# A change to a kernel

A Trainium2 kernel in raw Bass for eight cores. Each change is traced through the code before it is run; then its result is given, and at the end why.

## The inputs

From the reference program:

~~~python
D_MODEL = 1024
BATCH = 8
SEQ = 2048
DEPTH = 1
Q_BLOCK = 128
POOL_WIDTH = D_MODEL // 2
POOL_WINDOWS = (2, 4, 8, 16)
N_POOL_GROUPS = len(POOL_WINDOWS)
POOL_GROUP = POOL_WIDTH // N_POOL_GROUPS
SB_HEAD_DIM = 64
SB_HEADS = (D_MODEL // 2) // SB_HEAD_DIM
SB_WIDTH = SB_HEADS * SB_HEAD_DIM
IN_WIDTH = POOL_WIDTH + 3 * SB_WIDTH
N_BRANCHES = 2
D_FF = 4 * D_MODEL
RMS_EPS = 1e-6
def setup_inputs(seed: int = 0) -> dict:
    key = jax.random.key(seed)
    ks = jax.random.split(key, 20)
    f32 = jnp.float32
    nrm = lambda k, shape, fan_in: jax.random.normal(k, shape, f32) * (fan_in ** -0.5)
    gain = lambda k, n: 1.0 + 0.02 * jax.random.normal(k, (n,), f32)
    return {
        "x": jax.random.normal(ks[0], (BATCH, SEQ, D_MODEL), f32),
        "g_pre_mix": gain(ks[1], D_MODEL),
        "w_in": nrm(ks[2], (D_MODEL, IN_WIDTH), D_MODEL),
        "w_pool_mix": nrm(ks[3], (N_POOL_GROUPS, POOL_GROUP, POOL_GROUP), POOL_GROUP),
        "pool_scale": gain(ks[4], POOL_WIDTH),
        "w_br_pool": nrm(ks[5], (POOL_WIDTH, D_MODEL), POOL_WIDTH),
        "w_br_sb": nrm(ks[6], (SB_WIDTH, D_MODEL), SB_WIDTH),
        "w_gate": nrm(ks[7], (D_MODEL, N_BRANCHES * D_MODEL), D_MODEL),
        "b_gate": 0.01 * jax.random.normal(ks[8], (N_BRANCHES * D_MODEL,), f32),
        "w_out": nrm(ks[9], (D_MODEL, D_MODEL), D_MODEL),
        "g_post_mix": gain(ks[10], D_MODEL),
        "g_pre_mlp": gain(ks[11], D_MODEL),
        "w_up": nrm(ks[12], (D_MODEL, D_FF), D_MODEL),
        "w_down": nrm(ks[13], (D_FF, D_MODEL), D_FF),
        "g_post_mlp": gain(ks[14], D_MODEL),
    }
~~~

## The kernel

This version passes the check below. Parts that the changes do not touch are left out, as marked.

~~~python
import numpy as np
import ml_dtypes
from contextlib import ExitStack
import concourse.bass as bass
import concourse.mybir as mybir
from concourse.bass_utils import run_bass_kernel_spmd
F32 = mybir.dt.float32
BF16 = mybir.dt.bfloat16
I32 = mybir.dt.int32
AF = mybir.ActivationFunctionType
ALU = mybir.AluOpType
S = 2048
D = 1024
NT = S // 128
NP = 4
EPS = 1e-6
MAGIC = 1597463007.0
WIN = (2, 4, 8, 16)
NB = 3
UNITS = []
# ... lines 21 to 33 stand in the diff
            UNITS.append(("GA", _p, _dc, 0))
            UNITS.append(("GB", _p, _dc, 0))
        if _p == 0 and _dc in (1, 2):
            _add("PM", _dc - 1, 4)
        if _dc:
            UNITS.append(("BP", _p, _dc - 1, 0))
            UNITS.append(("BS", _p, _dc - 1, 0))
    if _p + 2 < NP:
        _add("T1", _p + 2, 4)
    for _t in range(4):
        _add("O", _p, 2, _t)
    if _p + 2 < NP:
        for _kind in "UQKV":
            _add(_kind, _p + 2, 4)
    _add("T2", _p, 4)
    if _p + 2 < NP:
        _add("PM", _p + 2, 4)
    _add("UP", _p, 32)
    for _half in range(2):
        for _pair in range(2):
            for _j in range(4):
                UNITS.append(("DN", _p, 2 * _pair, 4 * _half + _j))
                UNITS.append(("DN", _p, 2 * _pair + 1, 4 * _half + _j))
AT_U = {u: n for n, u in enumerate(UNITS)}
COST = {"T1": 1.5, "T2": 1.5, "PM": 1, "BP": 4, "BS": 4}
BANK = {}
DONE = {}
ACTS = {}
VECS = {}
# ... lines 63 to 65 left out
for _u in UNITS:
    _kind, _p, _i, _j = _u
    _first, _last = (_j % 4 == 0, _j % 4 == 3) if _kind == "DN" else (True, True)
    if _first:
        BANK[_u] = len(FREED)
        FREED.append(None)
    else:
# ... lines 73 to 79 stand in the diff
            _na += 1
            FREED[BANK[_u]] = ("a", _na)
        if _kind == "UP":
            _nr += 1
    DONE[_u], ACTS[_u], VECS[_u], RELS[_u] = _nd, _na, _nv, _nr
CHUNKS = []
CHUNK_OF = {}
def _chunk(key, units):
# ... lines 88 to 95 stand in the diff
    for _dh in range(2):
        _chunk(("o", _dh), [("O", _p, _dh, t) for t in range(4)])
    if _p + 2 < NP:
        for _c, _kind in enumerate("UQKV"):
            _chunk(("win", _c), [(_kind, _p + 2, i, 0) for i in range(4)])
    for _f in range(8):
        _chunk(("up", _f), [("UP", _p, 4 * _f + i, 0) for i in range(4)])
    for _half in range(2):
        for _j in range(4):
            _chunk(("dn", 4 * _half + _j), [("DN", _p, t, 4 * _half + _j) for t in range(4)])
# ... lines 106 to 120 stand in the diff
        for _q in range(4):
            for _c in range(_p, -1, -1):
                STEPS.append(dict(p=_p, hp=_hp, q=_q, c=_c, diag=_c == _p, c0=128 * _q if _c == _p else 0,
                                  first=_q == 0 and _c == _p, last=_q == 3 and _c == 0, grp=4 * _p + _hp))
NST = len(STEPS)
NSLOT = NST + 4
END_OF = [max(n for n, t in enumerate(STEPS) if t["p"] == p) for p in range(NP)]
# ... lines 128 to 134 stand in the diff
        done = got = 0.0
        for u in range(a, b + 1):
            done += COST.get(UNITS[u][0], 8)
            while n < last and (got + w[n - first]) / share <= done / total + 1e-9:
                got += w[n - first]
                n += 1
            out[u] = n
    for u in range(1, len(UNITS)):
        out[u] = max(out[u], out[u - 1])
    return out
SLOTS = _slots()
for _p in range(NP):
# ... lines 147 to 152 stand in the diff
        return nc.dram_tensor(name, list(shape), dt, kind="ExternalInput").ap()
    x_d = dram_in("x", [S, D])
    w_d = {"win": dram_in("w_in", [4, 128, 4096]), "g": dram_in("w_gb", [8, 128, 3072]), "o": dram_in("w_out", [2, 128, 4096]),
           "up": dram_in("w_up", [8, 128, 4096]), "dn": dram_in("w_down", [8, 128, 4096])}
    wpm_d = dram_in("w_pool_mix", [4, 128, 128])
    gains_d = dram_in("gains", [4, 128, D])
    pscale_d = dram_in("pscale", [128, 4])
    bgate_d = dram_in("bgate", [128, 16])
    invcnt_d = dram_in("invcnt", [128, 64])
# ... lines 162 to 168 stand in the diff
            return es.enter_context(nc.sbuf_tensor(name, list(shape), dt))
        def sem(name):
            return es.enter_context(nc.semaphore(name))
        KT_ = sb("KT", [128, 8192], BF16)
        VV_ = sb("VV", [128, 8192], BF16)
        QT_ = sb("QT", [128, 4096], BF16)
        HT_ = sb("HT", [128, 8192], BF16)
        OT_ = sb("OT", [128, 4096], BF16)
        YP_ = sb("YP", [128, 4096], BF16)
        ATB = sb("ATB", [128, 16384], BF16)
        H2_ = sb("H2", [128, 4096], BF16)
        WS = sb("WS", [128, 16384], BF16)
        RR_ = sb("RR", [128, 2052], F32)
        AA_ = sb("AA", [128, 3072], BF16)
        AS_ = sb("AS", [128, 2048], BF16)
        MSK = sb("MSK", [128, 512], F32)
        GN = sb("GN", [128, 4096], F32)
        X1 = sb("X1", [128, 4096], F32)
        HB = sb("HB", [128, 2048], BF16)
        JK = sb("JK", [128, 1024], BF16)
        IDN = sb("IDN", [128, 128], BF16)
        WPM = sb("WPM", [128, 512], BF16)
        PSC = sb("PSC", [128, 4], F32)
# ... lines 192 to 198 stand in the diff
        PD = [es.enter_context(nc.psum_tensor("pd%d" % i, [128, 512], F32)) for i in range(NB)]
        KT = KT_[:].rearrange("p (c t) -> p c t", c=4)
        VV = VV_[:].rearrange("p (t e) -> p t e", t=16)
        QT = [QT_[:, i * 2048:(i + 1) * 2048].rearrange("p (c t) -> p c t", c=4) for i in range(2)]
        HT = [HT_[:, i * 4096:(i + 1) * 4096].rearrange("p (k t) -> p k t", k=8) for i in range(2)]
        OT = [OT_[:, i * 2048:(i + 1) * 2048].rearrange("p (c t) -> p c t", c=4) for i in range(2)]
        YP = [YP_[:, i * 2048:(i + 1) * 2048].rearrange("p (c t) -> p c t", c=4) for i in range(2)]
# ... lines 206 to 217 left out
        OS = [ATf[:, 2048 + t * 1024:3072 + t * 1024] for t in range(4)]
        FFS = [H2f[:, t * 512:(t + 1) * 512] for t in range(4)]
        G1, G2, G3, G4 = [GN[:, i * 1024:(i + 1) * 1024] for i in range(4)]
        def x1(t):
            return X1[:, t * 1024:(t + 1) * 1024]
# ... lines 223 to 227 left out
            return ATB[:, 2048:4096] if p == 1 else ATB[:, 0:2048]
        def upool(p, i):
            if p == 1:
                return X1[:, i * 528:(i + 1) * 528]
            return ATf[:, 6144 + i * 528:6672 + i * 528] if i < 3 else H2f[:, (i - 3) * 528:(i - 2) * 528]
        def bank(u):
# ... lines 234 to 240 stand in the diff
            base = (CHUNK_OF[u] % 4) * 4096 + b * 128
            return WS[:, base:base + n]
        s_idn, s_msk, s_icn, s_psc, s_bgt, s_wpm = sem("idn"), sem("msk"), sem("icn"), sem("psc"), sem("bgt"), sem("wpm")
        s_gain = [sem("gain%d" % i) for i in range(4)]
        s_x = [sem("xin%d" % i) for i in range(NT)]
# ... lines 246 to 263 stand in the diff
            if BANK[u] >= NB:
                kind, n = FREED[BANK[u] - NB]
                e.wait_ge(da if kind == "a" else dv, n)
        def released(e, m):
            kind, p, i, j = CHUNKS[m][1]
            if kind == "DN" and j % 4 < 3:
                e.wait_ge(dnc, 6 * p + 3 * (j // 4) + j % 4 + 1)
# ... lines 271 to 277 stand in the diff
                e.wait_ge(s_v[m % 4], 16 * (m // 4 + 1 - n))
        def tensor(e):
            def attend(n):
                if n < NST:
                    t = STEPS[n]
                    p, hp, q, c, c0 = t["p"], t["hp"], t["q"], t["c"], t["c0"]
                    if n == 0 or STEPS[n - 1]["p"] != p:
                        e.wait_ge(da, ACTS[("K", p, 3, 0)])
                    if n:
                        e.wait_ge(sc_d, 2 * n - 1)
                    for hd in range(2):
                        rows = slice(64 * hd, 64 * hd + 64)
                        i = e.matmul(PZ[(2 * n + hd) % 3][:, c0:512], QT[p % 2][rows, hp, q * 128:q * 128 + 128],
                                     KT[rows, hp, c * 512 + c0:c * 512 + 512], start=True, stop=True)
                    i.then_inc(qk_d, 1)
                m = n - 2
                if 0 <= m < NST:
                    t = STEPS[m]
# ... lines 296 to 303 left out
                if 0 <= m < NST:
                    t = STEPS[m]
                    hp, q, c, b0 = t["hp"], t["q"], t["c"], t["c0"] // 128
                    e.wait_ge(ev_d, m + 1)
                    if t["first"] and t["grp"]:
                        e.wait_ge(ot_d, t["grp"])
                    if t["first"] and t["hp"] == 0:
                        e.wait_ge(da, ACTS[("V", t["p"], 3, 0)])
                    for b in range(b0, 4):
                        for hd in range(2):
                            i = e.matmul(PO[64 * hd:64 * hd + 64, q * 128:q * 128 + 128],
                                         VV[:, 4 * c + b, (2 * hp + hd) * 64:(2 * hp + hd) * 64 + 64],
                                         AS[m % 2][:, hd, b * 128:b * 128 + 128], start=t["first"] and b == b0,
# ... lines 317 to 323 stand in the diff
                    freed(e, u)
                if u in CHUNK_OF and OPENS[CHUNK_OF[u]] == u:
                    landed(e, CHUNK_OF[u])
                if kind in ("T1", "T2"):
                    e.wait_ge(hb1 if kind == "T1" else hb6, 4 * p + a + 1)
                    for k in range(8):
                        i = e.transpose(bank(u).bitcast(BF16)[:, k * 128:(k + 1) * 128], HBS[a % 2][:, k * 128:(k + 1) * 128], IDN[:])
                elif kind in ("Q", "K", "U"):
                    e.wait_ge(da, ACTS[("T1", p, 3, 0)])
                    for k in range(8):
                        i = e.matmul(bank(u), wblk(u, 4 * k + a), HT[p % 2][:, k, :], start=k == 0, stop=k == 7)
                elif kind == "V":
# ... lines 336 to 341 stand in the diff
                    for k in range(8):
                        i = e.matmul(bank(u), wblk(u, (0 if kind == "GA" else 8) + k), HT[p % 2][:, k, :], start=k == 0, stop=k == 7)
                elif kind in ("BP", "BS"):
                    src = YP[p % 2] if kind == "BP" else OT[p % 2]
                    if a == 0 and kind == "BP":
                        e.wait_ge(da, ACTS[("PM", p, 3, 0)])
                    elif a == 0:
                        e.wait_ge(ot_d, 4 * p + 4)
                    for k in range(4):
                        i = e.matmul(bank(u), wblk(u, (16 if kind == "BP" else 20) + k), src[:, k, :], start=k == 0, stop=k == 3)
                elif kind == "O":
                    for k in range(8):
                        if a == 0 and j == 0 and k in (0, 6, 7):
                            e.wait_ge(mt_d, 8 * p + max(6, k + 1))
                        i = e.matmul(bank(u), MT[:, k, j * 128:(j + 1) * 128], wblk(u, 4 * k, 512), start=k == 0, stop=k == 7)
                elif kind == "UP":
                    if a == 0:
                        e.wait_ge(da, ACTS[("T2", p, 3, 0)])
                    for k in range(8):
                        i = e.matmul(bank(u), wblk(u, 8 * (a % 4) + k), H2[:, k, :], start=k == 0, stop=k == 7)
                else:
                    if j < 4 and a == 0:
                        e.wait_ge(dv, VECS[("UP", p, 8 * j + 7, 0)])
                    for f in range(8):
                        i = e.matmul(bank(u), AT[:, 8 * (j % 4) + f, a * 128:(a + 1) * 128], wblk(u, 4 * f, 512),
                                     start=j % 4 == 0 and f == 0, stop=j % 4 == 3 and f == 7)
                if kind != "DN" or j % 4 == 3:
                    i.then_inc(dmm, 1)
                elif a == 3:
                    i.then_inc(dnc, 1)
                for k in range(SLOTS[n - 1] if n else 0, SLOTS[n]):
                    attend(k)
        def scalar(e):
# ... lines 375 to 381 stand in the diff
            def square_x1(p, t):
# ... lines 383 to 388 stand in the diff
                    for hd in range(2):
                        z = PZ[(2 * n + hd) % 3][:, c0:512]
                        e.activation(z, z, AF.Sigmoid, scale=-1.0).then_inc(sg_d, 1)
                m = n - 2
                if 0 <= m < NST:
                    c0 = STEPS[m]["c0"]
                    e.wait_ge(tr_d, m + 1)
# ... lines 396 to 419 stand in the diff
                    dst = HT[p % 2] if kind == "T1" else H2
                    if kind == "T2" and a == 0 and p + 2 < NP:
                        e.wait_ge(plt, 4 * p + 12)
                    e.activation(dst[:, :, a * 128:(a + 1) * 128], bank(u).bitcast(BF16).rearrange("p (k t) -> p k t", k=8),
                                 AF.Copy).then_inc(da, 1)
                elif kind == "Q":
                    e.activation(QT[p % 2][:, a, :], bank(u), AF.Copy, scale=0.125).then_inc(da, 1)
                elif kind == "K":
                    e.activation(KT[:, a, p * 512:(p + 1) * 512], bank(u), AF.Copy).then_inc(da, 1)
                elif kind == "V":
                    e.activation(VV[:, 4 * p + a, :], bank(u), AF.Copy).then_inc(da, 1)
                elif kind == "U":
                    if a == 0:
                        e.wait_ge(hb1, 8 if p < 2 else 4 * p + 4)
                    e.activation(upool(p, a)[:, 0:512], bank(u), AF.Copy).then_inc(da, 1)
                elif kind == "PM":
# ... lines 436 to 449 stand in the diff
                elif kind == "UP":
                    if a >= 2:
                        e.wait_ge(dv, VECS[("UP", p, a - 2, 0)])
                    e.activation(HALF[a % 2], bank(u), AF.Relu).then_inc(rel, 1)
                elif kind == "DN" and j == 3:
                    e.activation(FFS[a], bank(u), AF.Copy).then_inc(da, 1)
                    e.wait_ge(da, ACTS[u])
                    square(("da", 4 * p + a), FFS[a], st(MSA, 4 * p + a), JK[:, 0:512])
                elif kind == "DN" and j == 7:
                    square(("db", 4 * p + a), bank(u), st(MSB, 4 * p + a), JK[:, 0:512])
                for k in range(SLOTS[n - 1] if n else 0, SLOTS[n]):
                    attend(k)
        def vector(e):
            k = 0
            def chain(i):
                nonlocal k
# ... lines 466 to 484 stand in the diff
            def norm_x1(p, t):
                if t >= 2:
# ... lines 487 to 540 stand in the diff
                        e.wait_ge(sc_d, 2 * n)
                    for hd in range(2):
                        e.wait_ge(sg_d, 2 * n + hd + 1)
                        e.tensor_tensor_scan(out=r[:, hd, c0 + 1:513], data0=PZ[(2 * n + hd) % 3][:, c0:512],
                                             data1=MSK[:, 0:512 - c0], initial=1.0 if t["diag"] else prev[:, hd, 512:513],
                                             op0=ALU.mult, op1=ALU.max if t["diag"] else ALU.bypass).then_inc(sc_d, 1)
# ... lines 547 to 562 stand in the diff
                    e.wait_ge(da, ACTS[("GA" if b == 0 else "GB", p, a, 0)])
                    if a >= 2:
                        e.wait_ge(mt_d, 8 * p + a - 1)
                    e.tensor_tensor(out=PRD[a % 2][b], in0=bank(u), in1=SIG[a % 2][b], op=ALU.mult).then_inc(dv, 1)
# ... lines 567 to 583 stand in the diff
                    e.wait_ge(dmm, DONE[u])
                    e.wait_ge(rel, RELS[u])
                    e.tensor_tensor(out=AT[:, a, :], in0=bank(u), in1=HALF[a % 2], op=ALU.mult).then_inc(dv, 1)
                elif kind == "DN" and j == 7:
# ... lines 588 to 595 stand in the diff
                                           op1=ALU.mult).then_inc(dv, 1)
                    e.scalar_tensor_tensor(out=FFS[a], in0=FFS[a], scalar=st(RD, i), in1=G4[:, 0:512], op0=ALU.mult,
                                           op1=ALU.mult).then_inc(dfa, 1)
                for m in range(SLOTS[n - 1] if n else 0, SLOTS[n]):
                    attend(m)
        def pool(e):
            def cast(m):
# ... lines 603 to 610 stand in the diff
                if n >= 2:
                    e.wait_ge(su_d, n - 1)
                if t["diag"]:
                    e.memset(RR[n % 2][:, :, t["c0"]:t["c0"] + 1], 1.0).then_inc(rc_d, 1)
                else:
                    e.tensor_copy(RR[n % 2][:, :, 0:1], RR[(n - 1) % 2][:, :, 512:513]).then_inc(rc_d, 1)
            def attend(n):
                if n < NST:
                    r, c0 = RR[n % 2], STEPS[n]["c0"]
                    e.wait_ge(sc_d, 2 * n + 2)
                    if n + 1 < NST:
                        first_column(n + 1)
                    if n >= 3:
                        e.wait_ge(tr_d, n - 2)
                    e.wait_ge(rc_d, n + 1)
# ... lines 626 to 646 stand in the diff
                    e.wait_ge(dfa, 4 * p + a + 1)
                    e.tensor_tensor(out=x1(a)[:, 0:512], in0=FFS[a], in1=x1(a)[:, 0:512], op=ALU.add).then_inc(fin, 1)
                for k in range(SLOTS[n - 1] if n else 0, SLOTS[n]):
                    attend(k)
                if u in CHUNK_OF and CHUNKS[CHUNK_OF[u]][1] == u:
# ... lines 652 to 671 stand in the diff
                p = last[1]
                if kind == "g" and i == 4 and p + 2 < NP:
                    if p == 0:
                        e.wait_ge(plt, 8)
                    else:
                        e.wait_ge(dmm, DONE[("DN", p - 1, 3, 7)])
                        e.wait_ge(fin, 8 * p)
                    for t in range(4):
                        load_x(4 * p + 8 + t)
                if kind == "g" and i == 5 and p:
                    for t in range(4):
                        e.wait_ge(fin, 8 * p - 6 + 2 * t)
                        e.dma_start(out=out_d[(4 * p - 4 + t) * 128:(4 * p - 3 + t) * 128, :], in_=x1(t)).then_inc(s_out, 16)
                if kind == "g" and i == 7:
                    if p == 0:
                        for b in range(1, 4):
                            e.dma_start(out=GN[:, b * 1024:(b + 1) * 1024], in_=gains_d[b]).then_inc(s_gain[b], 16)
                    else:
                        e.wait_ge(s_out, 64 * p)
# ... lines 691 to 707 stand in the diff
            e.wait_ge(s_out, 16 * NT)
        with nc.Block() as block:
            block.tensor(tensor)
            block.scalar(scalar)
            block.vector(vector)
# ... lines 713 to 716 left out
def _consts():
# ... lines 718 to 724 left out
    for g, w in enumerate(WIN):
# ... lines 726 to 728 left out
def _turn(a):
    return np.ascontiguousarray(a.reshape(NP, 512, D)[:, ::-1].reshape(S, D))
# ... lines 731 to 733 left out
def kernel(x, g_pre_mix, w_in, w_pool_mix, pool_scale, w_br_pool, w_br_sb, w_gate, b_gate,
# ... lines 735 to 742 left out
    gains = np.stack([np.broadcast_to(f(g)[None, :], (128, D)) for g in
                      (g_pre_mix, g_post_mix, g_pre_mlp, g_post_mlp)]).copy()
# ... lines 745 to 749 left out
    up = f(w_up).reshape(8, 128, 8, 4, 128).transpose(2, 1, 3, 0, 4).reshape(8, 128, 4096)
    down = f(w_down).reshape(4, 8, 128, 2, 512).transpose(3, 0, 2, 1, 4).reshape(8, 128, 4096)
    shared = {
        "w_in": _columns(f(w_in), 4), "w_gb": np.ascontiguousarray(w_gb), "w_out": _columns(f(w_out), 2),
        "w_up": np.ascontiguousarray(up), "w_down": np.ascontiguousarray(down), "w_pool_mix": f(w_pool_mix),
# ... lines 755 to 760 left out
~~~

## The check

Each version is built for the chip and then run in the instruction-level simulator with its race detector on. The run must end, and the outputs must be finite and agree with the reference within bounds. A version can fail by a data race, a semaphore race, a deadlock, NaN or inf, wrong values, a read of memory that it has not written, or a refusal by the build. The simulator fills memory that was never written with NaN and refuses most reads of bytes that still belong to an earlier tile.

## Change 1, to the kernel above

~~~diff
--- before.py
+++ after.py
@@ -21,13 +21,11 @@
 def _add(kind, p, n, j=0):
     for i in range(n):
         UNITS.append((kind, p, i, j))
-_add("T1", 0, 4)
-_add("Q", 0, 4)
-_add("T1", 1, 4)
-_add("Q", 1, 4)
-for _kind in "VKU":
-    _add(_kind, 0, 4)
-    _add(_kind, 1, 4)
+for _p in range(2):
+    for _kind in ("T1", "Q", "K", "V"):
+        _add(_kind, _p, 4)
+for _p in range(2):
+    _add("U", _p, 4)
 for _p in range(NP):
     for _dc in range(9):
         if _dc < 8:
@@ -73,7 +71,7 @@
         BANK[_u] = BANK[(_kind, _p, _i, _j - 1)]
     if _last:
         _nd += 1
-        if _kind in ("BP", "BS", "UP") or (_kind == "DN" and _j == 7):
+        if _kind in ("BP", "BS", "UP", "O") or (_kind == "DN" and _j == 7):
             _nv += 1
             FREED[BANK[_u]] = ("v", _nv)
         else:
@@ -88,8 +86,8 @@
     for u in units:
         CHUNK_OF[u] = len(CHUNKS)
     CHUNKS.append((key, units[-1]))
-for _c, _kind in enumerate("QVKU"):
-    _chunk(("win", (1, 3, 2, 0)[_c]), [(_kind, p, i, 0) for p in range(2) for i in range(4)])
+for _c, _kind in enumerate("QKVU"):
+    _chunk(("win", (1, 2, 3, 0)[_c]), [(_kind, p, i, 0) for p in range(2) for i in range(4)])
 for _p in range(NP):
     for _dc in range(8):
         _chunk(("g", _dc), [(k, _p, _dc, 0) for k in ("GA", "GB", "BP", "BS")])
@@ -106,15 +104,19 @@
 FIRST_USE = {}
 for _m, (_key, _u) in enumerate(CHUNKS):
     FIRST_USE.setdefault(_key, _m)
-SCRATCH = {k: i for i, k in enumerate(sorted(FIRST_USE, key=lambda k: FIRST_USE[k]))}
 OPENS = {}
 for _u in UNITS:
     if _u in CHUNK_OF:
         OPENS.setdefault(CHUNK_OF[_u], _u)
 def is_cast(m):
-    return FIRST_USE[CHUNKS[m][0]] == m
-def stores_before(m):
+    return FIRST_USE[CHUNKS[m][0]] == m and CHUNKS[m][0][0] in ("win", "g", "o")
+def casts(m):
     return sum(1 for i in range(m % 4, m + 1, 4) if is_cast(i))
+COPIES = [("win", c) for c in range(4)] + [("up", f) for f in range(8)] + [("dn", j) for j in range(8)]
+COPIES += [("g", dc) for dc in range(8)] + [("o", dh) for dh in range(2)]
+COPY_AT = [(k, p, i, 0) for k, p in (("Q", 1), ("K", 1), ("V", 1), ("U", 0), ("U", 1)) for i in (0, 2)]
+COPY_AT += [("BS", 0, 6, 0), ("BS", 0, 7, 0)] + [(k, 2, i, 0) for k in "UQKV" for i in (0, 2)]
+COPY_AT += [("UP", 0, 2 * i, 0) for i in range(10)]
 STEPS = []
 for _p in range(NP):
     for _hp in range(4):
@@ -128,7 +130,7 @@
 def _slots():
     out = [0] * len(UNITS)
     n = 0
-    for lo, hi, first, last in ((("K", 0, 3, 0), ("GB", 0, 1, 0), 0, 21), (("GA", 0, 2, 0), ("DN", 2, 3, 6), 21, NSLOT)):
+    for lo, hi, first, last in ((("V", 0, 0, 0), ("GB", 0, 1, 0), 0, 21), (("GA", 0, 2, 0), ("DN", 2, 3, 6), 21, NSLOT)):
         a, b = AT_U[lo], AT_U[hi]
         w = [0.3 + (512 - STEPS[k]["c0"]) / 512 if k < NST else 0.5 for k in range(first, last)]
         total, share = sum(COST.get(UNITS[u][0], 8) for u in range(a, b + 1)), sum(w)
@@ -147,6 +149,11 @@
     assert SLOTS[AT_U[("BS", _p, 0, 0)] - 1] >= END_OF[_p] + 5, (_p, SLOTS[AT_U[("BS", _p, 0, 0)] - 1], END_OF[_p])
     if _p > 1:
         assert SLOTS[AT_U[("V", _p, 3, 0)]] <= END_OF[_p - 1] + 1
+POOL_AT = {}
+for _p in range(NP):
+    for _k in range(12):
+        _at = AT_U[("U", _p, 0, 0)] + (4 + _k // 2 + 2 * _p if _p < 2 else 4 + _k)
+        POOL_AT.setdefault(_at, []).append((_p, _k // 3, _k % 3))
 def build_nc():
     nc = bass.Bass("TRN2", target_bir_lowering=False)
     def dram_in(name, shape, dt=F32):
@@ -162,7 +169,7 @@
     ident_d = dram_in("ident", [128, 128], BF16)
     msk_d = dram_in("msk", [128, 512])
     out_d = nc.dram_tensor("out", [S, D], F32, kind="ExternalOutput").ap()
-    wbf_d = nc.dram_tensor("wbf", [len(SCRATCH), 128, 4096], BF16).ap()
+    wbf_d = nc.dram_tensor("wbf", [len(COPIES), 128, 4096], BF16).ap()
     es = ExitStack()
     with es:
         def sb(name, shape, dt):
@@ -192,7 +199,7 @@
         BGT = sb("BGT", [128, 16], F32)
         ICN = sb("ICN", [128, 64], F32)
         UH = sb("UH", [128, 64], F32)
-        ST = sb("ST", [128, 176], F32)
+        ST = sb("ST", [128, 192], F32)
         PZ = [es.enter_context(nc.psum_tensor("pz%d" % i, [128, 512], F32)) for i in range(3)]
         PT = es.enter_context(nc.psum_tensor("pt", [128, 1024], BF16))
         PO = es.enter_context(nc.psum_tensor("po", [128, 512], F32))
@@ -234,7 +241,7 @@
             return PD[BANK[u] % NB][:]
         def st(base, i, n=1):
             return ST[:, base + i:base + i + n]
-        MS1, MSO, MSX, MSA, MSB, R1, RO, RX, RD, VA, VB, T16 = 0, 16, 32, 48, 64, 80, 96, 112, 128, 144, 148, 152
+        MS1, MSO, MSP, MSX, MSA, MSB, R1, RO, RX, RD, VA, VB, T16 = 0, 16, 32, 48, 64, 80, 96, 112, 128, 144, 160, 164, 168
         def slot(m):
             return WS[:, (m % 4) * 4096:(m % 4) * 4096 + 4096]
         def wblk(u, b, n=128):
@@ -246,18 +253,20 @@
         s_r = [sem("resid%d" % i) for i in range(4)]
         s_w = [sem("wslot%d" % i) for i in range(4)]
         s_v = [sem("wback%d" % i) for i in range(4)]
-        s_c = [sem("wcopy%d" % i) for i in range(4)]
+        s_c = [sem("wcopy%d" % i) for i in range(len(COPIES))]
         s_out = sem("out")
         dmm, da, dv, rel, dnc = sem("dense_mm"), sem("dense_act"), sem("dense_vec"), sem("relu"), sem("down_chunk")
-        sq, hb1, hb6, so, xa, mt_d, plt, vs = (sem("squares"), sem("h"), sem("h2"), sem("out_norm"), sem("x1"), sem("merged"),
-                                               sem("pooled"), sem("vec_chain"))
+        sq, hb1, hb6, xa, mt_d, plt, vs = (sem("squares"), sem("h"), sem("h2"), sem("x1"), sem("merged"), sem("pooled"),
+                                           sem("vec_chain"))
         dfa, dfb, fin = sem("down_a"), sem("down_b"), sem("final")
         qk_d, sg_d, rc_d, sc_d, su_d = sem("qk"), sem("sig"), sem("carry"), sem("scan"), sem("att")
         tr_d, ev_d, av_d, ot_d = sem("att_tr"), sem("att_ev"), sem("av"), sem("ot")
         order = [("x", i) for i in range(8)]
         for p in range(NP):
             order += [("x", 4 * p + 8 + t) for t in range(4) if p + 2 < NP]
-            order += [("o", 4 * p + t) for t in range(4)] + [("x1", 4 * p + t) for t in range(4)]
+            for t in range(4):
+                order += [("o", 4 * p + t), ("p", 4 * p + t)]
+            order += [("x1", 4 * p + t) for t in range(4)]
             order += [("da", 4 * p + t) for t in range(4)] + [("db", 4 * p + t) for t in range(4)]
         nsq = {k: i + 1 for i, k in enumerate(order)}
         def freed(e, u):
@@ -271,7 +280,7 @@
             else:
                 e.wait_ge(dmm, DONE[CHUNKS[m][1]])
         def landed(e, m):
-            n = stores_before(m)
+            n = casts(m)
             if is_cast(m):
                 e.wait_ge(s_w[m % 4], 16 * n)
             else:
@@ -317,7 +326,6 @@
                                          stop=c == 0 and b == 3, skip_group_check=True)
                     i.then_inc(av_d, 1)
             e.wait_ge(s_idn, 16)
-            e.wait_ge(s_wpm, 16)
             for n, u in enumerate(UNITS):
                 kind, p, a, j = u
                 if kind != "DN" or j % 4 == 0:
@@ -336,6 +344,8 @@
                     for k in range(8):
                         i = e.matmul(bank(u), HT[p % 2][:, k, a * 128:(a + 1) * 128], wblk(u, 4 * k, 512), start=k == 0, stop=k == 7)
                 elif kind == "PM":
+                    if p == 0 and a == 0:
+                        e.wait_ge(s_wpm, 16)
                     e.wait_ge(plt, 4 * p + a + 1)
                     i = e.matmul(bank(u), WPM[:, a * 128:(a + 1) * 128], plt_of(p)[:, a * 512:(a + 1) * 512], start=True, stop=True)
                 elif kind in ("GA", "GB"):
@@ -375,7 +385,7 @@
             def square(key, src, dst, junk):
                 if nsq[key] > 1:
                     e.wait_ge(sq, nsq[key] - 1)
-                e.activation(junk, src, AF.Square, scale=1.0 / 32, accum_out=dst).then_inc(sq, 1)
+                e.activation(junk, src, AF.Square, scale=0.5, accum_out=dst).then_inc(sq, 1)
             def square_x(i):
                 e.wait_ge(s_x[i], 16)
                 square(("x", i), xs(i), st(MS1, i), JK[:])
@@ -383,6 +393,10 @@
                 e.wait_ge(xa, 4 * p + t + 1)
                 square(("x1", 4 * p + t), x1(t), st(MSX, 4 * p + t), JK[:])
             def attend(n):
+                m = n - 4
+                if 0 <= m < NST and STEPS[m]["last"]:
+                    e.wait_ge(av_d, m + 1)
+                    e.activation(OT[STEPS[m]["p"] % 2][:, STEPS[m]["hp"], :], PO[:], AF.Copy).then_inc(ot_d, 1)
                 if n < NST:
                     c0 = STEPS[n]["c0"]
                     e.wait_ge(qk_d, n + 1)
@@ -396,24 +410,21 @@
                     if m >= 2:
                         e.wait_ge(av_d, m - 1)
                     e.activation(AS[m % 2][:, :, c0:512], PT3[:, :, c0:512], AF.Copy).then_inc(ev_d, 1)
-                m = n - 4
-                if 0 <= m < NST and STEPS[m]["last"]:
-                    e.wait_ge(av_d, m + 1)
-                    e.activation(OT[STEPS[m]["p"] % 2][:, STEPS[m]["hp"], :], PO[:], AF.Copy).then_inc(ot_d, 1)
             square_x(0)
             square_x(1)
-            e.wait_ge(s_psc, 16)
-            e.wait_ge(s_bgt, 16)
             for n, u in enumerate(UNITS):
                 kind, p, a, j = u
-                if kind == "T1" and p == 0 and a < 2:
-                    square_x(2 + a)
+                if kind == "T1" and p == 0 and a == 0:
+                    square_x(2)
+                    square_x(3)
                 if kind == "Q" and p == 0:
                     square_x(4 + a)
                 if kind == "GA" and 2 <= a < 6 and p + 2 < NP:
                     square_x(4 * p + 8 + a - 2)
-                if kind == "K" and p >= 2:
-                    square_x1(p - 2, a)
+                b = UNITS[n - 5]
+                if b[0] == "O" and b[1] < 2 and b[2] == 1 and b[3] % 2:
+                    square_x1(b[1], b[3] - 1)
+                    square_x1(b[1], b[3])
                 if kind != "DN" or j % 4 == 3:
                     e.wait_ge(dmm, DONE[u])
                 if kind in ("T1", "T2"):
@@ -436,14 +447,14 @@
                     e.activation(YP[p % 2][:, a, :], bank(u), AF.Copy, scale=PSC[:, a:a + 1]).then_inc(da, 1)
                 elif kind in ("GA", "GB"):
                     b = 0 if kind == "GA" else 1
+                    if p == 0 and a == 0 and b == 0:
+                        e.wait_ge(s_psc, 16)
+                        e.wait_ge(s_bgt, 16)
                     if a >= 2:
                         e.wait_ge(dv, VECS[("BP" if b == 0 else "BS", p, a - 2, 0)])
                     e.activation(SIG[a % 2][b], bank(u), AF.Sigmoid, bias=BGT[:, 8 * b + a:8 * b + a + 1]).then_inc(da, 1)
                 elif kind == "O":
-                    e.activation(OS[j][:, a * 512:(a + 1) * 512], bank(u), AF.Copy).then_inc(da, 1)
-                    if a == 1:
-                        e.wait_ge(da, ACTS[u])
-                        square(("o", 4 * p + j), OS[j], st(MSO, 4 * p + j), JK[:])
+                    square(("o" if a == 0 else "p", 4 * p + j), bank(u), st(MSO if a == 0 else MSP, 4 * p + j), JK[:, 0:512])
                     if a == 1 and j == 3 and p >= 2:
                         for t in range(4):
                             square_x1(p, t)
@@ -466,19 +477,26 @@
                 k += 1
                 i.then_inc(vs, 1)
                 e.wait_ge(vs, k)
-            def rsqrt(v, y, w):
+            def rsqrt(v, y, w, n):
                 chain(e.tensor_scalar(out=y.bitcast(I32), in0=v.bitcast(I32), scalar1=-0.5, scalar2=MAGIC, op0=ALU.mult, op1=ALU.add))
-                for _ in range(2):
-                    chain(e.tensor_tensor(out=w, in0=y, in1=y, op=ALU.mult))
-                    chain(e.scalar_tensor_tensor(out=w, in0=w, scalar=-0.5, in1=v, op0=ALU.mult, op1=ALU.mult))
-                    chain(e.scalar_tensor_tensor(out=y, in0=w, scalar=1.5, in1=y, op0=ALU.add, op1=ALU.mult))
-            def rstd(ms, out, i, n):
-                chain(e.tensor_scalar(out=st(VA, 0, n), in0=st(ms, i, n), scalar1=EPS, scalar2=None, op0=ALU.add))
-                rsqrt(st(VA, 0, n), st(out, i, n), st(VB, 0, n))
+                for c in (-3.0, -12.0):
+                    if n == 1:
+                        chain(e.tensor_scalar(out=w, in0=y, scalar1=y, scalar2=v, op0=ALU.mult, op1=ALU.mult))
+                    else:
+                        chain(e.tensor_tensor(out=w, in0=y, in1=y, op=ALU.mult))
+                        chain(e.tensor_tensor(out=w, in0=w, in1=v, op=ALU.mult))
+                    chain(e.scalar_tensor_tensor(out=y, in0=w, scalar=c, in1=y, op0=ALU.add, op1=ALU.mult))
+            def rstd(out, i, n, ms, more=None):
+                if more is None:
+                    chain(e.tensor_scalar(out=st(VA, 0, n), in0=st(ms, i, n), scalar1=256 * EPS, scalar2=None, op0=ALU.add))
+                else:
+                    chain(e.scalar_tensor_tensor(out=st(VA, 0, n), in0=st(ms, i, n), scalar=256 * EPS, in1=st(more, i, n),
+                                                 op0=ALU.add, op1=ALU.add))
+                rsqrt(st(VA, 0, n), st(out, i, n), st(VB, 0, n), n)
             def norm_x(i, stats):
                 e.wait_ge(sq, nsq[("x", i + stats - 1 if stats else i)])
                 if stats:
-                    rstd(MS1, R1, i, stats)
+                    rstd(R1, i, stats, MS1)
                 if i % 4 >= 2 or i in (4, 5):
                     e.wait_ge(dmm, DONE[("T1", (i - 2) // 4, (i - 2) % 4, 0)])
                 e.scalar_tensor_tensor(out=HBS[i % 2], in0=xs(i), scalar=st(R1, i), in1=G1, op0=ALU.mult, op1=ALU.mult).then_inc(hb1, 1)
@@ -487,54 +505,54 @@
                     e.wait_ge(dmm, DONE[("T2", p, t - 2, 0)])
                 e.scalar_tensor_tensor(out=HBS[t % 2], in0=x1(t), scalar=st(RX, 4 * p + t), in1=G3, op0=ALU.mult,
                                        op1=ALU.mult).then_inc(hb6, 1)
-            def norm_out(p):
-                e.wait_ge(sq, nsq[("o", 4 * p + 3)])
-                rstd(MSO, RO, 4 * p, 4)
-                for t in range(4):
-                    e.scalar_tensor_tensor(out=OS[t], in0=OS[t], scalar=st(RO, 4 * p + t), in1=G2, op0=ALU.mult,
-                                           op1=ALU.mult).then_inc(so, 1)
-            def begin_x1(p):
-                e.wait_ge(sq, nsq[("x1", 4 * p + 3)])
-                rstd(MSX, RX, 4 * p, 4)
-                norm_x1(p, 0)
-                norm_x1(p, 1)
-            def pooling(p, g):
-                e.wait_ge(da, ACTS[("U", p, g, 0)])
-                if p == 0 and g == 0:
-                    e.wait_ge(hb1, 8)
-                    e.wait_ge(s_icn, 16)
+            def rstd_out(p, t):
+                e.wait_ge(sq, nsq[("p", 4 * p + t + 1)])
+                rstd(RO, 4 * p + t, 2, MSO, MSP)
+            def add_out(p, t):
+                e.wait_ge(s_r[t], 16 * (p + 1))
+                e.wait_ge(dv, VECS[("O", p, 1, t)])
+                e.scalar_tensor_tensor(out=x1(t), in0=OS[t], scalar=st(RO, 4 * p + t), in1=x1(t), op0=ALU.mult, op1=ALU.add).then_inc(xa, 1)
+            def rstd_x1(p, t):
+                e.wait_ge(sq, nsq[("x1", 4 * p + t + 1)])
+                rstd(RX, 4 * p + t, 2, MSX)
+            def pooling(p, g, part):
                 u, sa, sb_ = upool(p, g), upool(p, 4), upool(p, 5)
                 out = plt_of(p)[:, g * 512:(g + 1) * 512]
-                if p == 0:
-                    chain(e.memset(u[:, 512:528], 0.0))
+                cv = sb_ if g in (1, 3) else sa
+                if part == 0:
+                    e.wait_ge(da, ACTS[("U", p, g, 0)])
+                    if p == 0 and g == 0:
+                        e.wait_ge(hb1, 8)
+                        e.wait_ge(s_icn, 16)
+                    if p == 0:
+                        chain(e.memset(u[:, 512:528], 0.0))
+                    else:
+                        chain(e.tensor_copy(u[:, 512:528], UH[:, g * 16:(g + 1) * 16]))
+                    if p < NP - 1:
+                        chain(e.tensor_copy(UH[:, g * 16:(g + 1) * 16], u[:, 0:16]))
+                    chain(e.tensor_tensor(out=sa[:, 0:527], in0=u[:, 0:527], in1=u[:, 1:528], op=ALU.add))
+                elif part == 1:
+                    if g >= 1:
+                        chain(e.tensor_tensor(out=sb_[:, 0:525], in0=sa[:, 0:525], in1=sa[:, 2:527], op=ALU.add))
+                    if g >= 2:
+                        chain(e.tensor_tensor(out=sa[:, 0:521], in0=sb_[:, 0:521], in1=sb_[:, 4:525], op=ALU.add))
                 else:
-                    chain(e.tensor_copy(u[:, 512:528], UH[:, g * 16:(g + 1) * 16]))
-                if p < NP - 1:
-                    chain(e.tensor_copy(UH[:, g * 16:(g + 1) * 16], u[:, 0:16]))
-                chain(e.tensor_tensor(out=sa[:, 0:527], in0=u[:, 0:527], in1=u[:, 1:528], op=ALU.add))
-                cv = sa
-                if g >= 1:
-                    chain(e.tensor_tensor(out=sb_[:, 0:525], in0=sa[:, 0:525], in1=sa[:, 2:527], op=ALU.add))
-                    cv = sb_
-                if g >= 2:
-                    chain(e.tensor_tensor(out=sa[:, 0:521], in0=sb_[:, 0:521], in1=sb_[:, 4:525], op=ALU.add))
-                    cv = sa
-                if g >= 3:
-                    chain(e.tensor_tensor(out=sb_[:, 0:513], in0=sa[:, 0:513], in1=sa[:, 8:521], op=ALU.add))
-                    cv = sb_
-                if p:
-                    e.scalar_tensor_tensor(out=out, in0=cv[:, 0:512], scalar=1.0 / WIN[g], in1=u[:, 0:512], op0=ALU.mult,
-                                           op1=ALU.subtract).then_inc(plt, 1)
-                else:
-                    chain(e.scalar_tensor_tensor(out=out, in0=cv[:, 0:512], scalar=1.0 / WIN[g], in1=u[:, 0:512], op0=ALU.mult,
-                                                 op1=ALU.subtract))
-                    chain(e.tensor_tensor(out=st(T16, 0, 16), in0=cv[:, 496:512], in1=ICN[:, g * 16:(g + 1) * 16], op=ALU.mult))
-                    e.tensor_tensor(out=out[:, 496:512], in0=st(T16, 0, 16), in1=u[:, 496:512], op=ALU.subtract).then_inc(plt, 1)
-                e.wait_ge(plt, 4 * p + g + 1)
+                    if g >= 3:
+                        chain(e.tensor_tensor(out=sb_[:, 0:513], in0=sa[:, 0:513], in1=sa[:, 8:521], op=ALU.add))
+                    i = e.scalar_tensor_tensor(out=out, in0=cv[:, 0:512], scalar=1.0 / WIN[g], in1=u[:, 0:512], op0=ALU.mult,
+                                               op1=ALU.subtract)
+                    if p == 0:
+                        chain(i)
+                        chain(e.tensor_tensor(out=st(T16, 0, 16), in0=cv[:, 496:512], in1=ICN[:, g * 16:(g + 1) * 16], op=ALU.mult))
+                        i = e.tensor_tensor(out=out[:, 496:512], in0=st(T16, 0, 16), in1=u[:, 496:512], op=ALU.subtract)
+                    i.then_inc(plt, 1)
+                    e.wait_ge(plt, 4 * p + g + 1)
             def attend(n):
                 if n < NST:
                     t = STEPS[n]
                     c0, r, prev = t["c0"], RR[n % 2], RR[(n - 1) % 2]
+                    if n == 0:
+                        e.wait_ge(s_msk, 16)
                     if n >= 2:
                         e.wait_ge(su_d, n - 1)
                     if n:
@@ -547,16 +565,26 @@
             e.wait_ge(s_gain[0], 16)
             norm_x(0, 1)
             norm_x(1, 1)
-            e.wait_ge(s_msk, 16)
             for n, u in enumerate(UNITS):
                 kind, p, a, j = u
                 if kind == "T1" and a < 2:
-                    norm_x(4 * p + 2 + a, 1 if p < 2 else 0)
-                if kind == "Q" and p == 0 and a < 2:
-                    norm_x(4 + a, 1)
-                back = UNITS[n - 4]
-                if back[0] == "U":
-                    pooling(back[1], back[2])
+                    norm_x(4 * p + 2 + a, 2 if p == 0 and a == 0 else 0)
+                if kind == "Q" and p == 0 and a == 3:
+                    norm_x(4, 4)
+                    norm_x(5, 0)
+                for q, g, part in POOL_AT.get(n, []):
+                    pooling(q, g, part)
+                for ago, b in ((1, UNITS[n - 1]), (2, UNITS[n - 2]), (3, UNITS[n - 3]), (7, UNITS[n - 7]), (8, UNITS[n - 8])):
+                    if b[0] == "O" and b[1] < 2 and b[2] == 1 and b[3] % 2:
+                        if ago == 1:
+                            rstd_out(b[1], b[3] - 1)
+                        elif ago in (2, 3):
+                            add_out(b[1], b[3] - 3 + ago)
+                        elif ago == 7:
+                            rstd_x1(b[1], b[3] - 1)
+                        elif b[3] == 1:
+                            norm_x1(b[1], 0)
+                            norm_x1(b[1], 1)
                 if kind in ("BP", "BS"):
                     b = 0 if kind == "BP" else 1
                     e.wait_ge(dmm, DONE[u])
@@ -567,17 +595,23 @@
                     if b and a == 7 and p + 2 < NP:
                         norm_x(4 * p + 8, 4)
                         norm_x(4 * p + 9, 0)
-                elif kind == "O" and a == 1 and j == 3 and p >= 2:
-                    if p == 2:
+                elif kind == "O":
+                    if p == 0 and j == 0 and a == 0:
                         e.wait_ge(s_gain[1], 16)
-                    norm_out(p)
-                    begin_x1(p)
-                elif kind == "U" and p >= 2 and a == 2:
-                    e.wait_ge(s_gain[1], 16)
-                    norm_out(p - 2)
-                elif kind == "V" and p >= 2 and a == 0:
-                    e.wait_ge(s_gain[2], 16)
-                    begin_x1(p - 2)
+                        e.wait_ge(s_gain[2], 16)
+                    e.wait_ge(dmm, DONE[u])
+                    e.wait_ge(sq, nsq[("o" if a == 0 else "p", 4 * p + j)])
+                    e.tensor_tensor(out=OS[j][:, a * 512:(a + 1) * 512], in0=bank(u), in1=G2[:, a * 512:(a + 1) * 512],
+                                    op=ALU.mult).then_inc(dv, 1)
+                    if p >= 2 and a == 1 and j % 2:
+                        rstd_out(p, j - 1)
+                        add_out(p, j - 1)
+                        add_out(p, j)
+                    if p >= 2 and a == 1 and j == 3:
+                        rstd_x1(p, 0)
+                        norm_x1(p, 0)
+                        norm_x1(p, 1)
+                        rstd_x1(p, 2)
                 elif kind == "T2" and a < 2:
                     norm_x1(p, 2 + a)
                 elif kind == "UP":
@@ -588,8 +622,7 @@
                     i = 4 * p + a
                     e.wait_ge(s_gain[3], 16)
                     e.wait_ge(sq, nsq[("db", i)])
-                    chain(e.scalar_tensor_tensor(out=st(VA, 0), in0=st(MSA, i), scalar=EPS, in1=st(MSB, i), op0=ALU.add, op1=ALU.add))
-                    rsqrt(st(VA, 0), st(RD, i), st(VB, 0))
+                    rstd(RD, i, 1, MSA, MSB)
                     if a >= 2:
                         e.wait_ge(fin, 2 * i - 2)
                     e.scalar_tensor_tensor(out=HALF[a % 2], in0=bank(u), scalar=st(RD, i), in1=G4[:, 512:1024], op0=ALU.mult,
@@ -603,8 +636,6 @@
                 kind, i = CHUNKS[m][0]
                 if m >= 4:
                     released(e, m - 4)
-                    if is_cast(m - 4):
-                        e.wait_ge(s_c[m % 4], 16 * stores_before(m - 4))
                 e.dma_start(out=slot(m)[:, 0:3072] if kind == "g" else slot(m), in_=w_d[kind][i]).then_inc(s_w[m % 4], 16)
             def first_column(n):
                 t = STEPS[n]
@@ -626,21 +657,16 @@
                     e.tensor_tensor(out=AA[n % 3][:, :, c0:512], in0=r[:, :, c0:512], in1=r[:, :, c0 + 1:513],
                                     op=ALU.subtract).then_inc(su_d, 1)
             for m in range(4):
+                if m:
+                    e.wait_ge(s_x[2 * m + 1], 16)
                 cast(m)
-                if m == 1:
-                    e.dma_start(out=WPM[:].rearrange("p (g d) -> p g d", g=4), in_=wpm_d.rearrange("g p d -> p g d")).then_inc(s_wpm, 16)
+            e.dma_start(out=WPM[:].rearrange("p (g d) -> p g d", g=4), in_=wpm_d.rearrange("g p d -> p g d")).then_inc(s_wpm, 16)
             first_column(0)
             for n, u in enumerate(UNITS):
                 kind, p, a, j = u
                 if kind == "BS":
                     e.wait_ge(dv, VECS[u])
                     e.tensor_tensor(out=MT[:, a, :], in0=PRD[a % 2][0], in1=PRD[a % 2][1], op=ALU.add).then_inc(mt_d, 1)
-                elif (kind == "U" and p >= 2 and a == 3) or (kind == "O" and p >= 2 and a == 1 and j == 3):
-                    q = p - 2 if kind == "U" else p
-                    for t in range(4):
-                        e.wait_ge(s_r[t], 16 * (q + 1))
-                        e.wait_ge(so, 4 * q + t + 1)
-                        e.tensor_tensor(out=x1(t), in0=OS[t], in1=x1(t), op=ALU.add).then_inc(xa, 1)
                 elif kind == "DN" and j == 7:
                     e.wait_ge(dv, VECS[u])
                     e.tensor_tensor(out=x1(a)[:, 512:1024], in0=HALF[a % 2], in1=x1(a)[:, 512:1024], op=ALU.add).then_inc(fin, 1)
@@ -652,20 +678,23 @@
                     m = CHUNK_OF[u] + 4
                     if m < len(CHUNKS) and is_cast(m):
                         cast(m)
+                if u in COPY_AT:
+                    c = COPY_AT.index(u)
+                    (kind, i), n3 = COPIES[c], 3072 if COPIES[c][0] == "g" else 4096
+                    e.dma_start(out=wbf_d[c][:, 0:n3], in_=w_d[kind][i]).then_inc(s_c[c], 16)
         def sync(e):
             def load_x(i):
                 e.dma_start(out=xs(i), in_=x_d[i * 128:(i + 1) * 128, :]).then_inc(s_x[i], 16)
-            load_x(0)
-            e.dma_start(out=GN[:, 0:1024], in_=gains_d[0]).then_inc(s_gain[0], 16)
             e.dma_start(out=IDN[:], in_=ident_d).then_inc(s_idn, 16)
-            load_x(1)
-            load_x(2)
-            load_x(3)
-            e.dma_start(out=PSC[:], in_=pscale_d).then_inc(s_psc, 16)
-            e.dma_start(out=BGT[:], in_=bgate_d).then_inc(s_bgt, 16)
-            e.dma_start(out=MSK[:], in_=msk_d).then_inc(s_msk, 16)
+            for i in range(4):
+                load_x(i)
+                if i == 0:
+                    e.dma_start(out=GN[:, 0:1024], in_=gains_d[0]).then_inc(s_gain[0], 16)
+                    e.dma_start(out=PSC[:], in_=pscale_d).then_inc(s_psc, 16)
+                    e.dma_start(out=BGT[:], in_=bgate_d).then_inc(s_bgt, 16)
             for i in range(4, 8):
                 load_x(i)
+            e.dma_start(out=MSK[:], in_=msk_d).then_inc(s_msk, 16)
             e.dma_start(out=ICN[:], in_=invcnt_d).then_inc(s_icn, 16)
             for m in range(len(CHUNKS)):
                 (kind, i), last = CHUNKS[m]
@@ -691,17 +720,11 @@
                     for t in range(4):
                         e.dma_start(out=x1(t), in_=x_d[(4 * p + t) * 128:(4 * p + t + 1) * 128, :]).then_inc(s_r[t], 16)
                 n = 3072 if kind == "g" else 4096
-                copy = wbf_d[SCRATCH[(kind, i)]][:, 0:n]
-                if is_cast(m):
-                    landed(e, m)
-                    e.dma_start(out=copy, in_=slot(m)[:, 0:n]).then_inc(s_c[m % 4], 16)
-                else:
-                    f = FIRST_USE[(kind, i)]
+                if not is_cast(m):
+                    c = COPIES.index((kind, i))
                     released(e, m - 4)
-                    e.wait_ge(s_c[f % 4], 16 * stores_before(f))
-                    if is_cast(m - 4):
-                        e.wait_ge(s_c[m % 4], 16 * stores_before(m - 4))
-                    e.dma_start(out=slot(m)[:, 0:n], in_=copy).then_inc(s_v[m % 4], 16)
+                    e.wait_ge(s_c[c], 16)
+                    e.dma_start(out=slot(m)[:, 0:n], in_=wbf_d[c][:, 0:n]).then_inc(s_v[m % 4], 16)
             for t in range(4):
                 e.wait_ge(fin, 26 + 2 * t)
                 e.dma_start(out=out_d[(12 + t) * 128:(13 + t) * 128, :], in_=x1(t)).then_inc(s_out, 16)
~~~

### Trace

1. Hunks in order.
- UNITS: new start order T1, Q, K, V for each p, then U0, U1.
- "O" joins the `dv` releasers.
- First chunks become Q, K, V, U.
- SCRATCH gives way to COPIES/COPY_AT, with 30 `s_c` semaphores and `wbf_d`.
- First slot range starts at V(0,0); POOL_AT is added.
- ST grows to 192 with MSP added.
- `so` is removed; the `order` of squares is changed.
- `s_wpm`, `s_psc`, `s_bgt`, `s_msk` waits move.
- Squares use scale 0.5; the OT copy moves to the top of scalar `attend`.
- O units: scalar squares the bank, vector multiplies by G2.
- `rsqrt`/`rstd` are rewritten; pooling is split in three parts.
- `add_out` moves from Pool to Vector.
- Pool: x-gated casts and DRAM copies. Sync: reordered loads, and no store of slots.

2. Arithmetic of `rstd`. With scale 0.5 the sum over 1024 columns is 256·mean, and v = 256·(mean+EPS). The first pass computes (w−3)·y = −2·N(y), N being the Newton step. The second has w = 4N²v, and (w−12)(−2N) = 16N(1.5−0.5N²v). The result is 16·rsqrt(v), which is rsqrt(mean+EPS). MSO+MSP and MSA+MSB are halves of one row and are added. The n==1 form takes two [128,1] F32 pointer scalars; the Trainium skill's VectorE page asks only for a shared dtype. Correct values.

3. ST layout: MS1 0, MSO 16, MSP 32, MSX 48, MSA 64, MSB 80, R1 96, RO 112, RX 128, RD 144–159, VA 160, VB 164, T16 168–183, within 192. At most four columns of VA/VB are used. The growth is 64 bytes per partition.

4. Does an early attention slot wait on a V that PE has not issued? Range costs: V 32, T1 6, Q, K, V, U, U 160, GA/GB 32, so 230. Slot weights: 14.8 for p=0 plus 5.75, so 20.55. V(0,0): 0.035 against 0.063, no slot. V(0,1): 0.070, slot 0. V(0,3): 0.139, slot 1 (0.114). The first AV product belongs to a later slot, after V(0,3). Step 16 (p=1) needs 0.783, that is 180.2 units of cost, reached at the second U1 unit, after K1 and V1. The range ends at slot 21, and the assert needs END_OF[0]+5 = 20. Closed.

5. Start-up norms. T1(0,0): scalar squares x2, x3, and vector `norm_x(2,2)` waits for both. Q(0,3): scalar squares x7 before its `dmm` wait, and vector `norm_x(4,4)` waits sq 8. HBS[0] for x4 waits DONE T1(0,2). T1(1,0) and T1(1,1) do x6, x7 with ready statistics. No cycle.

6. Early attention also begins before x6, x7 are normed. Could `xs` share RR, AA or AS? The lines for `xs` are left out, and no printed line shows such sharing. The printed `hb1` waits of 8 guard the pooling buffers. Not established as a fault.

7. Moved waits. PSC is first read in PM, after GA(0,0), which now waits `s_psc` and `s_bgt`. MSK is first read in vector `attend(0)`, which waits. WPM is waited at PM(0,0). Pool's waits on s_x[3], s_x[5], s_x[7] meet loads that sync issues without gates.

8. Pooling. With b = AT_U[U,0,0], p=0 runs at b+4..b+9 and p=1 at b+10..b+15. PM0 starts at b+12 and PM1 at b+20. For p=2, with O starting at B, pooling is at B+12..B+23; T2 starts at B+24 and scalar waits `plt` 4p+12. `cv` is sa, sb, sa, sb for g=0..3, as before. Every intermediate is chained through `vs`, and each `plt` increments once.

9. O units. PE fills a bank. Scalar squares it with `sq`, and vector waits `dmm` and that `sq` before reading it and raising `dv`. FREED says "v". Scalar's read is complete before the vector read, so two engines never share the bank at once, the collision the Trainium skill's PSUM page describes. The order o,p for t=0..3 matches UNITS order O(0,t), O(1,t).

10. p<2 follow-up. O(1,1) is B+3: `rstd_out` at B+4, `add_out` 0, 1 at B+5, B+6, scalar squares x1 0, 1 at B+8, after all O squares. Vector `rstd_x1` comes at B+10, norms at B+11. O(1,3) is B+7: adds at B+9, B+10, squares B+12, `rstd_x1` B+14, norms at T2. Negative indices reach only DN. Order matches `nsq`. `add_out` waits `dv` for OS, and later x1 reads follow `xa` through `sq`.

11. p>=2: at O(1,3) scalar waits `xa` 4p+4 after its own square; vector raises it after seeing that square, then waits for the x1 squares. No circular wait.

12. Weight copies. COPIES has 4+8+8+8+2 = 30; COPY_AT has 10+2+8+10 = 30, all distinct. win copies go at Q1/K1; up at V1, U0, U1, BS 6, 7; dn at the U..V units of p=2; g and o at UP(0). Each precedes the unit needing it in Pool order, and sync waits its own semaphore at 16. The F32-to-BF16 copy is issued from GpSimd, where the Trainium skill's DMA page places casts. Slots are now read only by PE, so `released` suffices. Slot counts: m=14 on slot 2 has casts 2, 6, 10 before it, so it waits s_v 16·(14//4+1−3)=16, its first.

13. Sync runs ahead without `landed`. X1 at g7, p=0 is loaded soon after `plt` 8. U1's pooling in X1 ends with that count, so its reads are complete. GN columns from 1024 are printed only as G2–G4, first read at O behind `s_gain`.

14. OT copy moved up: at slot L+4 it waits av L+1, issued at PE slot L+3; PE's next group waits `ot_d` in slot L+4. No cycle. New semaphores leave the total near a hundred, below the 256 on the core, of which some are reserved.

15. Weighing. The riskiest new access is sync's earlier X1 load over p=1's pooling buffers, closed by `e.wait_ge(plt, 8)`. Next is the shared O bank, closed by the `sq` wait. The left-out alias lines leave a small residue. The forecast is that the run ends with matching outputs.

Verdict before the run: it passes the check (chance of passing: 80 in 100).

### Result

The version passed the check. It also gave the right result on a Trainium2 chip.

## Why change 1 passed

A near version failed with a data race:

~~~text
RaceCondition: Single-core race (core 0)
READ(ST) without proper synchronization with prior op WRITE(ST) which is DVE instruction #25, but this READ is only synchronized with DVE instructions through #24.
Prior Instruction I-9955 : DVE TensorScalarPtr out=[dt.float32@ST_set+160:[[192, 128], [1, 4]]] in=[dt.float32@ST_set+4:[[192, 128], [1, 4]], 0.000256] op0=AluOpType.add reverse0=False op1=AluOpType.bypass reverse1=False apply_transpose=False is_tensor_scalar_addr=False is_scalar_tensor_tensor=False is_tensor_tensor_scan=False negate_second_output=False  update:S[vec_chain]++1
[cut]
~~~

From that version to this one:

~~~diff
--- before.py
+++ after.py
@@ -150,4 +150,9 @@
     if _p > 1:
         assert SLOTS[AT_U[("V", _p, 3, 0)]] <= END_OF[_p - 1] + 1
+POOL_AT = {}
+for _p in range(NP):
+    for _k in range(12):
+        _at = AT_U[("U", _p, 0, 0)] + (4 + _k // 2 + 2 * _p if _p < 2 else 4 + _k)
+        POOL_AT.setdefault(_at, []).append((_p, _k // 3, _k % 3))
 def build_nc():
     nc = bass.Bass("TRN2", target_bir_lowering=False)
@@ -568,15 +573,13 @@
                     norm_x(4, 4)
                     norm_x(5, 0)
-                for part in range(3):
-                    b = UNITS[n - 4 - part]
-                    if b[0] == "U":
-                        pooling(b[1], b[2], part)
-                for k, b in ((1, UNITS[n - 1]), (2, UNITS[n - 2]), (3, UNITS[n - 3]), (7, UNITS[n - 7]), (8, UNITS[n - 8])):
+                for q, g, part in POOL_AT.get(n, []):
+                    pooling(q, g, part)
+                for ago, b in ((1, UNITS[n - 1]), (2, UNITS[n - 2]), (3, UNITS[n - 3]), (7, UNITS[n - 7]), (8, UNITS[n - 8])):
                     if b[0] == "O" and b[1] < 2 and b[2] == 1 and b[3] % 2:
-                        if k == 1:
+                        if ago == 1:
                             rstd_out(b[1], b[3] - 1)
-                        elif k in (2, 3):
-                            add_out(b[1], b[3] - 3 + k)
-                        elif k == 7:
+                        elif ago in (2, 3):
+                            add_out(b[1], b[3] - 3 + ago)
+                        elif ago == 7:
                             rstd_x1(b[1], b[3] - 1)
                         elif b[3] == 1:
~~~

The place most easily broken is the counter in `vector`. `chain` declares `nonlocal k`, raises it by one with each `vs` increment and waits `e.wait_ge(vs, k)`. Any loop in `vector` itself that binds `k` therefore rewrites the value to be waited for. The line that keeps it right is `for ago, b in ((1, UNITS[n - 1]), ...`. The other new loop binds `q, g, part`, and the slot loop binds `m`.

The near version wrote `for k, b in ((1, UNITS[n - 1]), ... (8, UNITS[n - 8]))`. By the first pass, twenty chained instructions had run: 6 and 6 for `norm_x(0, 1)` and `norm_x(1, 1)`, then 8 for `norm_x(2, 2)`. The loop left `k` at 8. At Q(0,3), `norm_x(4, 4)` chained its first add and waited for 9, a count long passed.

That add is the message's prior write: input at ST column 4, output at column 160, four columns, constant 0.000256, which is 256·EPS. With the four `hb1` instructions added, it is DVE instruction 25, as printed. The unprotected reader is likely the first instruction of `rsqrt`, which reads VA.

The deciding rule is Python scoping in the code. The skill's VectorE page supports the need for the wait: the pipeline flush does not make a same-engine read-after-write safe.

The trace in hindsight. The forecast was right. Steps 2, 8 and 10 did the most: the rsqrt algebra, the pooling positions and the O follow-up all recount. The gap is the counter: step 8 says "Every intermediate is chained through `vs`", but no step asked whether the new loops in `vector` rebind the `k` that `chain` counts with. Here they do not, so the claim holds, though the trace did not check it. Step 6 rested on left-out lines for `xs`, and step 14 took the AV slot from left-out lines; the passing run reports no fault at either. Step 15 named the X1 load as the riskiest access, while the near version broke at the chain counter.

To carry over. When a change adds a loop to a function whose inner helper counts semaphore increments through `nonlocal`, compare every new loop variable with the counter's name: a rebinding leaves the increments in place and makes the waits ask for a wrong count, which passes too early if it is too low.
